# A change to a kernel

A Trainium2 kernel in raw Bass. Each change is traced through the code before it is run; then its result is given, and at the end why.

## The inputs

From the reference program:

~~~python
D_MODEL = 1024
BATCH = 1
SEQ = 512
DEPTH = 1
DEC_BATCH = 8
DEC_SEQ = 1
PAST_LEN = 1024
PAGE_SIZE = 128
HEAD_DIM = 64
POOL_WINDOWS = (2, 4, 8, 16)
POOL_WIDTH = D_MODEL // 4
POOL_GROUP = POOL_WIDTH // len(POOL_WINDOWS)
POOL_STATE = max(POOL_WINDOWS) - 1
NSA_WIDTH = D_MODEL // 2
NSA_HEADS = NSA_WIDTH // HEAD_DIM
NSA_KV_HEADS = 2
NSA_REP = NSA_HEADS // NSA_KV_HEADS
N_BRANCH = 3
CMP_BLOCK = 32
CMP_STRIDE = 16
CMP_HIDDEN = 2 * HEAD_DIM
SEL_BLOCK = 64
SEL_TOPK = 16
CMP_PER_SEL = SEL_BLOCK // CMP_STRIDE
WINDOW = 512
FORCE_BONUS = 1000.0
MEM_LEN = 256
MEM_WIDTH = D_MODEL - POOL_WIDTH - NSA_WIDTH
MEM_HEADS = 4
MEM_HEAD_DIM = MEM_WIDTH // MEM_HEADS
ROPE_DIM = HEAD_DIM // 4
ROPE_THETA = 500000.0
N_EXPERT_GROUPS = 4
EXPERTS_PER_GROUP = 8
TOP_K_INNER = 2
EXPERT_FF = 512
Q_BLOCK = 128
N_KV_SLOTS = 4
NSA_KV_WIDTH = N_BRANCH * 2 * NSA_KV_HEADS * HEAD_DIM
GATE_WIDTH = NSA_HEADS * N_BRANCH
EPS = 1e-6
~~~

The reference program's inputs, by name, type and shape:

~~~text
x_prompt: float32 [1, 512, 1024]
x_sample: float32 [8, 1, 1024]
cache_kv: float32 [1, 80, 128, 4, 2, 64]
cache_win: float32 [1, 8, 512, 2, 2, 64]
state_pool: float32 [1, 8, 15, 256]
cache_mem_kv: float32 [1, 8, 256, 2, 4, 64]
page_table: int32 [8, 8]
mem_prompt: float32 [1, 256, 1024]
g_attn: float32 [1, 1024]
w_in: float32 [1, 1024, 1816]
g_q: float32 [1, 64]
g_k: float32 [1, 3, 64]
pe_cmp: float32 [1, 2, 32, 64]
w_cmp1: float32 [1, 2, 2048, 128]
w_cmp2: float32 [1, 2, 128, 64]
w_pool: float32 [1, 4, 64, 64]
s_pool: float32 [1, 256]
g_mem: float32 [1, 1024]
w_mem_kv: float32 [1, 1024, 512]
g_mq: float32 [1, 64]
g_mk: float32 [1, 64]
g_mix: float32 [1, 1024]
w_out: float32 [1, 1024, 1024]
g_ffn: float32 [1, 1024]
w_router1: float32 [1, 1024, 4]
b_router1: float32 [1, 4]
w_router2: float32 [1, 1024, 4, 8]
b_router2: float32 [1, 4, 8]
w_gate: float32 [1, 4, 8, 1024, 512]
w_up: float32 [1, 4, 8, 1024, 512]
w_down: float32 [1, 4, 8, 512, 1024]
~~~

## The kernel

This version passes the check below. Parts that the changes do not touch are left out, as marked.

~~~python
from contextlib import ExitStack
import concourse.bass as bass
from concourse import mybir
F32 = mybir.dt.float32
BF16 = mybir.dt.bfloat16
I32 = mybir.dt.int32
U32 = mybir.dt.uint32
ALU = mybir.AluOpType
ACT = mybir.ActivationFunctionType
AX = mybir.AxisListType
P = 128
D = 1024
KD = D // P
# ... lines 14 to 41 left out
NEXP = 32
FF = 512
KF = FF // P
CAP = 64
# ... lines 46 to 48 left out
QMAX = (NTOK - 1) // CAP
UNIT = KD * FF
# ... lines 51 to 66 left out
C_EI = C_E8 + 8
C_TOK = C_EI + 64
C_CAP = C_TOK + TILES + 1
# ... lines 70 to 102 left out
        before = ((tout + P - tin < win) & (tout + P - tin > 0)) / np.float32(win)
# ... lines 104 to 133 left out
    def then(self, ins):
        self.n += 1
        ins.then_inc(self.sem, 1)
        self.eng.wait_ge(self.sem, self.n)
class Kernel:
# ... lines 139 to 142 left out
    def sb(self, name, shape, dt=F32, stack=None):
        return (stack or self.stack).enter_context(self.nc.sbuf_tensor(name, shape, dt))
    def sem(self, name, stack):
        self.n_sems += 1
        s = self.nc.alloc_semaphore(f"{name}_{self.n_sems}")
# ... lines 148 to 150 left out
    def close(self, stage):
        stage.close()
        self.nc.clear_and_free_semaphores(self.stage_sems)
        self.nc.all_engine_barrier()
        self.stage_sems = []
# ... lines 156 to 163 left out
    def project(self):
        nc, I, O = self.nc, self.ins, self.outs
        st = ExitStack()
# ... lines 167 to 181 left out
        S = lambda n: self.sem(n, st)
# ... lines 183 to 254 left out
        def gpsimd(pool):
            pool.wait_ge(win_in, 64)
            src = I["cache_win"].rearrange("(b n) c -> b (n c)", b=NB)
            dst = O["win_s"].rearrange("(b n) c -> b (n c)", b=NB)
            w = (T - 1) * 256
            pool.dma_start(dst[:, 0:w].rearrange("b (a n) -> b a n", a=7), src[:, 256:256 + w].rearrange("b (a n) -> b a n", a=7)).then_inc(self.moved, 16)
            src = I["state_pool"].rearrange("(b n) c -> b (n c)", b=NB)
            dst = O["pool_s"].rearrange("(b n) c -> b (n c)", b=NB)
            pool.dma_start(dst[:, 0:(STATE - 1) * 256], src[:, 256:STATE * 256]).then_inc(self.moved, 16)
# ... lines 264 to 316 left out
        def scalar(act):
            def root(t):
                act.wait_ge(ms_ready, t + 1)
                nc.scalar.activation(stat[0:rows[t], t, 2:3], stat[0:rows[t], t, 1:2], ACT.Sqrt).then_inc(rms_ready, 1)
            def roots(t):
                n = groups(t)[1]
                act.wait_ge(gms_ready, t + 1)
                nc.scalar.activation(gstat[0:rows[t], t, 0:n], gstat[0:rows[t], t, 0:n], ACT.Sqrt).then_inc(grms_ready, 1)
            def take_x(t):
                act.wait_ge(xT_in_psum, t + 1)
                if t >= 2:
                    act.wait_ge(z_in_psum, done(t - 1))
                nc.scalar.copy(xT[:, t % 2, :, 0:rows[t]], pt[:, :, 0:rows[t]]).then_inc(xT_ready, 1)
            root(0)
            root(1)
            take_x(0)
            for t in range(n_items):
                r = rows[t]
                if t + 1 < n_items:
                    take_x(t + 1)
                if t + 2 < n_items:
                    root(t + 2)
                for a in range(chunks[t]):
                    act.wait_ge(z_in_psum, done(t) + a + 1)
                    dst = memz[:, t, :] if t < first else z[0:r, t - first, a * ZC:(a + 1) * ZC]
                    nc.scalar.copy(dst, in_psum(t, a)).then_inc(z_ready, 1)
                act.wait_ge(z_ready, done(t + 1))
                at, n = groups(t)
                if t >= 2:
                    act.wait_ge(z_done, t - 1)
                nc.scalar.activation(junk[0:r, t % 2, 0:n * HD], zt(t)[0:r, at:at + n * HD], ACT.Square).then_inc(sq_ready, 1)
                roots(t)
        def tensor(pe):
            def turn(t):
                r = rows[t]
                pe.wait_ge(xn_ready, t + 1)
                if t >= 1:
                    pe.wait_ge(xT_ready, t)
                for k in range(KD):
                    ins = nc.tensor.transpose(pt[:, k, 0:r], xn[0:r, t % 2, k:D:KD], self.c(C_ID, r, r))
                ins.then_inc(xT_in_psum, 1)
            def bank_free(t, a):
                if t == first and a < 2:
                    pe.wait_ge(z_ready, a + 1)
                if t > first:
                    pe.wait_ge(z_ready, done(t - 1) + a + 1)
            def product(t, a, k):
                r = rows[t]
                rhs = w_in[k][:, a * ZC:(a + 1) * ZC] if t >= first else w_mem[:, k, :]
                ins = nc.tensor.matmul(in_psum(t, a), xT[:, t % 2, k, 0:r], rhs, start=(k == 0), stop=(k == KD - 1))
                if k == KD - 1:
                    ins.then_inc(z_in_psum, 1)
            pe.wait_ge(consts_in, 16)
            turn(0)
            for t in range(n_items):
                if t + 1 < n_items:
                    turn(t + 1)
                pe.wait_ge(xT_ready, t + 1)
                if t == 0:
                    pe.wait_ge(wmem_in, 16)
                if t == first or t == sample:
                    for a in range(4):
                        bank_free(t, a)
                    for k in range(KD):
                        if t == first and k % 2 == 0:
                            pe.wait_ge(win_in, 16 * (k // 2 + 1))
                        for a in range(4):
                            product(t, a, k)
                else:
                    for a in range(chunks[t]):
                        bank_free(t, a)
                        for k in range(KD):
                            product(t, a, k)
        st.close()
# ... lines 391 to 406 left out
    def stream(self):
        nc, I, O = self.nc, self.ins, self.outs
        st = ExitStack()
        S = lambda n: self.sem(n, st)
# ... lines 411 to 413 left out
        xk, KsT, KwT, KmT, gxk, _, xv, gxv, _, Q, Qm, w2, w2pad, imp, scb, sst, kTn, gat, g64, hbias, zb, _, winK, memK = self.front_parts(
# ... lines 415 to 439 left out
        ps, z = self.ps, self.z
# ... lines 441 to 452 left out
        def half_free(eng, i):
            eng.wait_ge(sorted_, i + 1)
            eng.wait_ge(vs_ready, sum(s < NB for s, _ in HALVES[:i + 1]))
# ... lines 456 to 599 left out
        def sync(sp):
            sp.wait_ge(self.turned_x, N_ITEMS)
            sp.dma_start(w2[:, :, :], I["w_cmp2"].rearrange("q p n -> p q n")).then_inc(w_in_, 16)
            for i in range(4, len(HALVES)):
                half_free(sp, i - 4)
                if HALVES[i][0] == NB:
                    sp.wait_ge(self.stored, 16 * (2 + 4 * TILES + 5 + 1))
                self.load_half(sp, i)
            srcw = I["cache_win"].rearrange("(b p j) c -> b p j c", b=NB, j=4)
            srcm = I["cache_mem"].rearrange("(b p j) c -> b p j c", b=NB, j=2)
            for b in range(NB):
                sp.dma_start(Vw[:, b, :, :], srcw[b, :, :, 128:256]).then_inc(v_in, 16)
            for u in range(2):
                half_free(sp, len(HALVES) - 2 + u)
                for b in range(4):
                    sp.dma_start(Vm[u][:, b, :, :], srcm[4 * u + b, :, :, 256:512]).then_inc(v_in, 16)
# ... lines 616 to 875 left out
        st.close()
        return sync, gpsimd, vector, scalar, tensor
    def project_and_stream(self, st):
        project, stream = self.project(), self.stream()
        block = st.enter_context(self.nc.Block("project_and_stream"))
        @block.vector
        def _(dve):
            project[2](dve)
            stream[2](dve)
        @block.sync
        def _(sp):
            project[0](sp)
            stream[0](sp)
        @block.gpsimd
        def _(pool):
            project[1](pool)
            stream[1](pool)
        @block.scalar
        def _(act):
            project[3](act)
            stream[3](act)
        @block.tensor
        def _(pe):
            project[4](pe)
            stream[4](pe)
        self.close(st)
# ... lines 902 to 927 left out
        I = self.ins
# ... lines 929 to 939 left out
    def attend(self):
        nc, I, O = self.nc, self.ins, self.outs
        st = ExitStack()
        S = lambda n: self.sem(n, st)
        ps, z = self.ps, self.z
# ... lines 945 to 994 left out
        before_u = {u: last_of[(t - (1 if kind in ("sel", "win") else 2), kind)] for u, (t, kind, _) in enumerate(units) if t >= (1 if kind in ("sel", "win") else 2)}
# ... lines 996 to 1011 left out
        def sync(sp):
            sp.dma_start(self.bands, I["bands"]).then_inc(self.bands_in, 16)
            for j in range(2):
                sp.dma_start(mz[:, j, :], O["mem_p"][j * P:(j + 1) * P, :]).then_inc(mz_in, 16)
            self.load_mix(sp)
        def gpsimd(pool):
            def square(a):
                pool.wait_ge(ssq_in_psum, a + 1)
                if a == 0:
                    pool.wait_ge(os_out, 1)
                    pool.wait_ge(ys_out, 1)
                    nc.gpsimd.tensor_tensor(sqT[:, :, 0:NB], mT[:, :, T:NTOK], mT[:, :, T:NTOK], ALU.mult).then_inc(squared, 1)
                else:
                    t = a - 1
                    pool.wait_ge(o_out, t + 1)
                    m = mT[:, 2:KD, t * P:t * P + P]
                    nc.gpsimd.tensor_tensor(sqT[:, 2:KD, :], m, m, ALU.mult).then_inc(squared, 1)
            for v in range(NV):
                if v == 5:
                    square(0)
                for t in after_end(2, v):
                    square(t + 1)
            square(TILES)
        def tensor(pe):
            for n, (srcs, _) in enumerate(pre):
# ... lines 1037 to 1405 left out
        return st, (sync, gpsimd, vector, scalar, tensor)
    def mix(self):
        nc, I, O = self.nc, self.ins, self.outs
        st = ExitStack()
        S = lambda n: self.sem(n, st)
        ps = self.ps
# ... lines 1412 to 1419 left out
        room, at = self.front[:, 4 * D + KD * NTOK:], 0
# ... lines 1421 to 1436 left out
        def sync(sp):
            sp.wait_ge(valued, NV)
            for i in range(2, NT):
                t = OUT_ORDER[i]
                sp.dma_start(xin[i][0:ROWS[t], :], I["x"][t * P:t * P + ROWS[t], :]).then_inc(x_in[i], 16)
            between = [(6, 7), (0, 1), (2,), (10,), (3,)]
            for i, t in enumerate(OUT_ORDER):
                r = ROWS[t]
                if i == 2:
                    sp.wait_ge(normed, TILES + 1)
                if i == 3:
                    sp.wait_ge(stored[1], 32)
                if i == NT - 1:
                    sp.wait_ge(h_in_psum, hcount[i])
                for u in between[i]:
                    self.load_unit(sp, u)
                sp.wait_ge(hn_ready, i + 1)
                sp.dma_start(self.hn_dram[t * P:t * P + r, :], hn[0:r, i % 2, :]).then_inc(stored[i % 2], 16)
                sp.dma_start(O["y"][t * P:t * P + r, :], h[i][0:r, :]).then_inc(stored[i % 2], 16)
            for u in (4, 9):
                self.load_unit(sp, u)
            sp.wait_ge(stored[0], 32 * ((NT + 1) // 2))
            sp.wait_ge(stored[1], 32 * (NT // 2))
            sp.wait_ge(l_in_psum, NT)
            self.load_unit(sp, 8)
            sp.wait_ge(l_out, NT)
            self.load_unit(sp, 5)
        def gpsimd(pool):
            pool.wait_ge(valued, NV)
            nc.gpsimd.memset(both[:, :, :], 0.0).then_inc(cleared, 1)
            nc.gpsimd.memset(lg[:, :, :], 0.0).then_inc(cleared, 1)
            pool.wait_ge(table_ready, 1)
            pool.wait_ge(stored[0], 32 * ((NT + 1) // 2))
            pool.wait_ge(stored[1], 32 * (NT // 2))
            pool.wait_ge(l_in_psum, NT)
            for p in range(2):
                self.gather(pool, p)
        def tensor(pe, last_ssq):
# ... lines 1475 to 1514 left out
            def stay_awake(n):
                for _ in range(n):
# ... lines 1517 to 1555 left out
        def scalar(act):
            def route(i):
                r = ROWS[OUT_ORDER[i]]
                act.wait_ge(hT_in_psum, i + 1)
                if i >= 2:
                    act.wait_ge(l_in_psum, i - 1)
                nc.scalar.copy(hT[:, i % 2, :, 0:r], ps[:, 4:6, :].rearrange("p a (k t) -> p (a k) t", t=P)[:, :, 0:r]).then_inc(hT_ready, 1)
            for i, t in enumerate(OUT_ORDER):
                r = ROWS[t]
                if t == TILES:
                    act.wait_ge(h_in_psum, hcount[i])
                    for a in range(4):
                        ins = nc.scalar.copy(spread[0:r, 256 * a:256 * a + 256], ps[32 * a:32 * a + r, 2 * (i % 2), 0:256])
                    ins.then_inc(h_copied, 1)
                if i >= 1:
                    route(i - 1)
                act.wait_ge(hms, i + 1)
                nc.scalar.activation(sq[0:r, 1:2], sq[0:r, 0:1], ACT.Sqrt).then_inc(hroot, 1)
            route(NT - 1)
            act.wait_ge(lclear, 1)
            nc.scalar.activation(ro[:, :, 0:5], ro[:, :, 0:5], ACT.Exp).then_inc(lexp, 1)
        def vector(dve, late_scales):
# ... lines 1578 to 1652 left out
            ch.then(nc.vector.scalar_tensor_tensor(f(40, 8), f(24, 8), NEG, f(16, 8), ALU.mult, ALU.add))
            first_top(f(32, 8), f(40, 8), C_E8, 8, f(52, 2))
            nc.vector.tensor_tensor(f(4, 1), f(52, 1), f(50, 1), ALU.subtract).then_inc(lclear, 1)
            for k in range(2):
                ins = nc.vector.tensor_tensor(one[:, :, k, :].rearrange("p t (g e) -> p t g e", g=4), f(8, 4).unsqueeze(3).broadcast_to([P, NT, 4, 8]),
                                              f(24 + 8 * k, 8).unsqueeze(2).broadcast_to([P, NT, 4, 8]), ALU.mult)
            ch.then(ins)
            nc.vector.tensor_tensor(both[:, 0:TILES, :], one[:, 0:TILES, 0, :], one[:, 0:TILES, 1, :], ALU.add)
            nc.vector.tensor_tensor(both[0:NB, TILES, :], one[0:NB, TILES, 0, :], one[0:NB, TILES, 1, :], ALU.add).then_inc(pair_ready, 1)
            each = lambda a: a.broadcast_to([P, NT, 2, NEXP])
            one3, prod3 = (a.rearrange("p t k e -> p (t k) e") for a in (one, prod))
            for k in range(2):
                nc.vector.scalar_tensor_tensor(hot_tok[:, :, k, :], self.c(C_TOK, NT).unsqueeze(2).broadcast_to([P, NT, NEXP]), -float(FAR), one[:, :, k, :], ALU.add, ALU.mult)
            dve.wait_ge(cnt_in_psum, 1)
            ch.then(nc.vector.tensor_tensor(prod, one, each(ps[:, 7, 0:NT * NEXP].rearrange("p (t e) -> p t e", t=NT).unsqueeze(2)), ALU.mult))
            ch.then(nc.vector.tensor_reduce(rank, prod3, AX.X, ALU.add))
            nc.vector.tensor_tensor(slot_hot, rank.unsqueeze(2).broadcast_to([P, 2 * NT, CAP]),
                                    self.c(C_EI, CAP).unsqueeze(1).broadcast_to([P, 2 * NT, CAP]), ALU.is_equal).then_inc(hot_ready, 1)
            dve.wait_ge(lexp, 1)
            ch.then(nc.vector.tensor_reduce(f(54, 1), f(0, 4), AX.X, ALU.add))
            ch.then(nc.vector.tensor_scalar(f(55, 1), f(4, 1), 1.0, None, ALU.add))
            ch.then(nc.vector.tensor_tensor(f(54, 1), f(54, 1), f(55, 1), ALU.mult))
            ch.then(nc.vector.reciprocal(pw[:, :, 0:1], f(54, 1)))
            ch.then(nc.vector.tensor_tensor(pw[:, :, 1:2], pw[:, :, 0:1], f(4, 1), ALU.mult))
            nc.vector.tensor_tensor(hot_w, one, each(pw.unsqueeze(3)), ALU.mult).then_inc(hot_w_ready, 1)
            dve.wait_ge(table_in_psum, 1)
            ch.then(nc.vector.tensor_scalar(row, ps[:, 0, 0:NEXP], float(FAR), self.c(C_LAST, 1), ALU.add, ALU.min))
            for a in range(2):
                half = slice(CAP * a, CAP * a + CAP)
                ins = nc.vector.tensor_copy(self.pairs[half, :], row[half, a:NEXP:2])
            ins.then_inc(table_ready, 1)
            nc.vector.tensor_scalar(self.halves[:, 0:NEXP], row, 2.0, self.c(C_HALF, 1), ALU.mult, ALU.add)
            dve.wait_ge(tot_in_psum, 1)
            ch.then(nc.vector.tensor_copy(total, ps[:, 6, 64:64 + NEXP]))
            ch.then(nc.vector.tensor_tensor(many.rearrange("p (e q) -> p e q", q=QMAX), total[0:1, :].unsqueeze(2).broadcast_to([1, NEXP, QMAX]),
                                            self.c(C_CAP, QMAX, 1).unsqueeze(1).broadcast_to([1, NEXP, QMAX]), ALU.is_gt))
            ch.then(nc.vector.tensor_reduce(f(60, 1)[0:1, 0, :], many, AX.X, ALU.add))
            nc.vector.tensor_copy(self.n_over[:, :], f(60, 1)[0:1, 0, :])
# ... lines 1691 to 1721 stand in the diff
        return self.units[u % RING][h].rearrange("p (j d) -> p j d", d=D)
    def load_unit(self, sp, u, parts=(0, 1)):
        n, m = u // 3, u % 3
        if m < 2:
            src = self.ins[("w_gate", "w_up")[m]].rearrange("(e p k) f -> e p k f", p=P, k=KD)[n]
            for j in parts:
                sp.dma_start(self.gate_or_up(u, j), src[:, 4 * j:4 * j + 4, :]).then_inc(self.unit_in[j][u % RING], 16)
        else:
            src = self.ins["w_down"].rearrange("(e h p j) d -> e p h j d", h=2, p=P, j=KF // 2)[n]
            for j in parts:
                sp.dma_start(self.down_half(u, j), src[:, j, :, :]).then_inc(self.unit_in[j][u % RING], 16)
    def gather(self, pool, p):
        pool.indirect_dma_start(out=self.xg[:, p % 2, :], out_offset=None, in_=self.hn_dram,
                                in_offset=bass.IndirectOffsetOnAxis(ap=self.pairs[:, p:p + 1].bitcast(U32), axis=0),
                                bounds_check=NTOK - 1, oob_is_err=False).then_inc(self.xg_in[p % 2], 16)
    def experts(self):
        nc, I, O = self.nc, self.ins, self.outs
        st = ExitStack()
        S = lambda n: self.sem(n, st)
        ps, xg, xg_in, unit_in = self.ps, self.xg, self.xg_in, self.unit_in
        FH = FF // 2
        _, _, xT, gc, hh, yb = self.front_parts((UNIT, UNIT, 4 * KD * CAP, 2 * FH, 2 * FH, D))
        hT = self.c(C_CAUS, KF * CAP)
        xT = xT.rearrange("p (j k s) -> p j k s", j=2, k=KD)
        gc, hh, yb = (a.rearrange("p (j n) -> p j n", j=2) for a in (gc, hh, yb))
        hT = hT.rearrange("p (k s) -> p k s", k=KF // 2)
        (x_turned, xT_ready, gate_done, up_done, ge_ready, hh_ready, h_turned, hT_ready, y_in_psum, y_copied, y_out, steps) = (
            S(n) for n in ("x_turned", "xTe_ready", "gate_done", "up_done", "ge_ready", "hh_ready",
                           "h_turned", "hTe_ready", "ye_in_psum", "y_copied", "y_out", "experts_dve"))
        rows = O["y"].rearrange("n (a d) -> (n a) d", a=2)
        NU = 3 * NEXP
        first_half = S("first_half")
        uses = [(0, 0), (0, 1)] + [(n + d, m) for n in range(NEXP) for d, m in ((1, 0), (1, 1), (0, 2)) if n + d < NEXP]
        place = {3 * n + m: i for i, (n, m) in enumerate(uses)}
        (tile_free, o_w_in, o_xg_in, o_x_turned, o_xT, o_gate_up, o_ge, o_a1, o_hh, o_h_turned, o_hT, o_y_psum, o_y_ready, o_y_out) = (
            S(n) for n in ("tile_free", "o_w_in", "o_xg_in", "o_x_turned", "o_xT", "o_gate_up", "o_ge", "o_a1",
                           "o_hh", "o_h_turned", "o_hT", "o_y_psum", "o_y_ready", "o_y_out"))
        o_hot_ready, o_table_in_psum, o_tables_ready = (S(n) for n in ("o_hot_ready", "o_table_in_psum", "o_tables_ready"))
        NT = TILES + 1
        o_sizes = [2 * NT * NEXP, 2 * NT * CAP, 4 * NT * NOVER, NEXP * QMAX, 3 * NEXP, 60, NOVER, NOVER * NEXP]
        o_prod, o_slot_hot, o_tile_hot, o_many, o_scan, o_place, o_row, o_last = (self.w_b[:, sum(o_sizes[:j]):sum(o_sizes[:j + 1])] for j in range(8))
        o_slot_hot = o_slot_hot.rearrange("p (n s) -> p n s", s=CAP)
        o_tile_hot = o_tile_hot.rearrange("p (n m s) -> p n m s", m=2, s=NOVER)
        o_x = xT[:, 0, 0:4, :].rearrange("p k s -> p (k s)").rearrange("p (k s) -> p k s", s=CAP)
        def needed(eng):
            return eng.If(eng.value_load(self.n_over[0:1, 0:1], min_val=0, max_val=NOVER) > 0)
        def scatter(pool, n, slot, sem):
# ... lines 1769 to 1777 stand in the diff
                n, m = (u - RING) // 3, (u - RING) % 3
                sp.wait_ge(first_half, place[u - RING] + 1)
                self.load_unit(sp, u, (0,))
                sp.wait_ge((gate_done, up_done, y_in_psum)[m], 2 * n + 2)
                self.load_unit(sp, u, (1,))
            with needed(sp):
                sp.wait_ge(y_in_psum, 2 * NEXP)
                vg, vu = (I[w].rearrange("(e p k) f -> e p k f", p=P, k=KD) for w in ("w_gate", "w_up"))
                vd = I["w_down"].rearrange("(e h p j) d -> e p h j d", h=2, p=P, j=KF // 2)
                with sp.Fori(0, NOVER) as j:
                    sp.wait_ge(tile_free, j + 1)
                    e = sp.value_load(self.over_e[0:1, bass.ds(j, 1)], min_val=0, max_val=NEXP - 1)
# ... lines 1790 to 1797 stand in the diff
                if n % 2 == 0 and n // 2 + 3 < NEXP // 2:
                    pool.wait_ge(x_turned, n + 4)
                    self.gather(pool, n // 2 + 3)
                pool.wait_ge(y_copied, n + 1)
                if n >= 1:
                    pool.wait_ge(y_out, 16 * n)
                scatter(pool, n, n % 2, y_out)
            pool.wait_ge(self.moved, 32)
            pool.wait_ge(y_out, 16 * NEXP)
            with needed(pool):
                pool.wait_ge(x_turned, NEXP)
                pool.wait_ge(y_copied, NEXP)
                pool.wait_ge(o_tables_ready, 1)
                pool.sem_inc(tile_free, 1)
                for j in range(NOVER):
                    n = NEXP + j
                    pool.indirect_dma_start(out=xg[0:CAP, 0, :], out_offset=None, in_=self.hn_dram,
                                            in_offset=bass.IndirectOffsetOnAxis(ap=self.over_rows[:, j:j + 1].bitcast(U32), axis=0),
                                            bounds_check=NTOK - 1, oob_is_err=False).then_inc(o_xg_in, 16)
                    pool.wait_ge(o_y_ready, j + 1)
# ... lines 1818 to 1825 stand in the diff
                for k in range(chunks):
                    dst, src = ps[:, out, m * k:m * k + m], rows[:, k:w:chunks]
                    if k == 0:
                        ins = nc.tensor.matmul(dst, src, ident, start=True, stop=True)
                    else:
                        ins = nc.tensor.transpose(dst, src, ident)
                return ins
            def arrived(u, half):
                pe.wait_ge(unit_in[half][u % RING], 16 * (u // RING + 1))
            def gate_up(n):
                pe.wait_ge(xT_ready, n // 2 * 2 + 2)
                slot = n % 2
                for m, bank, done in ((0, slot, gate_done), (1, 2 + slot, up_done)):
                    w = [self.gate_or_up(3 * n + m, j) for j in range(2)]
                    for k in range(KD):
                        if k % 4 == 0:
                            arrived(3 * n + m, k // 4)
                        for h in range(2):
                            ins = nc.tensor.matmul(ps[h * CAP:h * CAP + CAP, bank, 0:FH], xT[:, n // 2 % 2, k, CAP * slot:CAP * slot + CAP], w[k // 4][:, k % 4, h * FH:h * FH + FH],
                                                   start=(k == 0), stop=(k == KD - 1))
                            if k == KD - 1:
                                ins.then_inc(done, 1)
                        if k == KD // 2 - 1:
                            ins.then_inc(first_half, 1)
            def turn_x(p, half):
                if half == 0:
                    pe.wait_ge(xg_in[p % 2], 16 * (p // 2 + 1))
                if 2 * p + half >= 1:
                    pe.wait_ge(xT_ready, 2 * p + half)
                for k in range(4 * half, 4 * half + 4):
                    ins = nc.tensor.transpose(ps[:, 4, P * (k % 4):P * (k % 4) + P], xg[:, p % 2, k:D:KD], self.consts[:, C_ID:C_ID + P])
                ins.then_inc(x_turned, 1)
            def down(n):
                pe.wait_ge(hT_ready, n + 1)
                wd = [self.down_half(3 * n + 2, h) for h in range(2)]
# ... lines 1861 to 1877 left out
            turn_x(0, 1)
            for n in range(NEXP):
                gate_up(n)
                if n + 2 < NEXP:
                    turn_x(n // 2 + 1, n % 2)
                if n >= 1:
                    down(n - 1)
                turn_h(n)
            down(NEXP - 1)
            with needed(pe):
                pe.wait_ge(y_copied, NEXP)
                pe.wait_ge(o_hot_ready, 1)
                for n in range(2 * NT):
                    r = ROWS[n // 2]
                    for a in range(2):
                        ins = nc.tensor.matmul(ps[CAP * a:CAP * a + CAP, 0, 0:2 * NOVER], o_slot_hot[0:r, n, :], o_tile_hot[0:r, n, :, :].rearrange("p m s -> p (m s)"),
                                               start=(n == 0), stop=(n == 2 * NT - 1))
                ins.then_inc(o_table_in_psum, 1)
                with pe.Fori(0, NOVER) as j:
                    pe.wait_ge(o_xg_in, j * 16 + 16)
                    turn(4, xg[0:CAP, 0, :], KD).then_inc(o_x_turned, 1)
                    pe.wait_ge(o_xT, j + 1)
                    pe.wait_ge(o_w_in, j * 48 + 48)
                    for u in range(2):
                        for k in range(KD):
                            for h in range(2):
                                ins = nc.tensor.matmul(ps[h * CAP:h * CAP + CAP, 2 * u, 0:FH], o_x[:, k, :], self.gate_or_up(u, k // 4)[:, k % 4, h * FH:h * FH + FH],
                                                       start=(k == 0), stop=(k == KD - 1))
                    ins.then_inc(o_gate_up, 1)
                    pe.wait_ge(o_hh, j + 1)
                    turn(5, hh[:, 0, :], KF // 2).then_inc(o_h_turned, 1)
                    pe.wait_ge(o_hT, j + 1)
                    for k in range(KF):
                        h, i = k // (KF // 2), k % (KF // 2)
                        for a in range(2):
# ... lines 1913 to 1920 stand in the diff
                nc.vector.tensor_copy(xT[:, p % 2, 4 * half:4 * half + 4, :].rearrange("p k s -> p (k s)"), ps[:, 4, :]).then_inc(xT_ready, 1)
            def act_fn(n):
                slot = n % 2
                g, u = ps[0:2 * CAP, slot, 0:FH], ps[0:2 * CAP, 2 + slot, 0:FH]
                dve.wait_ge(ge_ready, n + 1)
                ch.then(nc.vector.scalar_tensor_tensor(gc[:, slot, :], gc[:, slot, :], 1.0, g, ALU.add, ALU.mult))
                dve.wait_ge(up_done, n * 2 + 2)
                nc.vector.tensor_tensor(hh[:, slot, :], gc[:, slot, :], u, ALU.mult).then_inc(hh_ready, 1)
            def take_h(n):
                dve.wait_ge(h_turned, n + 1)
                nc.vector.tensor_copy(hT[:, :, :].rearrange("p k s -> p (k s)"), ps[:, 5, 0:KF * CAP]).then_inc(hT_ready, 1)
            take_x(0, 0)
            take_x(0, 1)
            for n in range(NEXP):
                act_fn(n)
                if n + 2 < NEXP:
                    take_x(n // 2 + 1, n % 2)
                take_h(n)
            with needed(dve):
                dve.wait_ge(y_in_psum, 2 * NEXP)
                one, total, rank, pw, _ = self.kept()
                one3, prod3 = one.rearrange("p t k e -> p (t k) e"), o_prod.rearrange("p (n e) -> p n e", e=NEXP)
                place = o_place.rearrange("p (j n) -> p j n", j=6)
                base, full, tile, slot = (place[:, j, :] for j in range(4))
                experts, steps_of = self.c(C_EI, NEXP), self.c(C_CAP, QMAX)
                over, a, b = (o_scan[:, NEXP * j:NEXP * j + NEXP] for j in range(3))
                many = o_many.rearrange("p (e q) -> p e q", q=QMAX)
                ch.then(nc.vector.tensor_tensor(many, total.unsqueeze(2).broadcast_to([P, NEXP, QMAX]),
                                                steps_of.unsqueeze(1).broadcast_to([P, NEXP, QMAX]), ALU.is_gt))
                ch.then(nc.vector.tensor_reduce(over, many, AX.X, ALU.add))
                ch.then(nc.vector.tensor_copy(a, over))
                d = 1
                while d < NEXP:
                    nc.vector.tensor_copy(b[:, 0:d], a[:, 0:d])
                    ch.then(nc.vector.tensor_tensor(b[:, d:NEXP], a[:, d:NEXP], a[:, 0:NEXP - d], ALU.add))
# ... lines 1956 to 1960 left out
                ch.then(nc.vector.tensor_reduce(o_row[0:1, :], last, AX.X, ALU.add))
                ch.then(nc.vector.tensor_scalar(self.over_e[:, :], o_row[0:1, :], float(NEXP - 1), None, ALU.min))
                ch.then(nc.vector.tensor_tensor(b, a, over, ALU.subtract))
                ch.then(nc.vector.tensor_tensor(prod3, one3, b.unsqueeze(1).broadcast_to([P, 2 * NT, NEXP]), ALU.mult))
                ch.then(nc.vector.tensor_reduce(base, prod3, AX.X, ALU.add))
                many = o_many[:, 0:2 * NT * QMAX].rearrange("p (n q) -> p n q", q=QMAX)
                ch.then(nc.vector.tensor_tensor(many, rank.unsqueeze(2).broadcast_to([P, 2 * NT, QMAX]),
                                                steps_of.unsqueeze(1).broadcast_to([P, 2 * NT, QMAX]), ALU.is_ge))
                ch.then(nc.vector.tensor_reduce(full, many, AX.X, ALU.add))
                ch.then(nc.vector.scalar_tensor_tensor(slot, full, -float(CAP), rank, ALU.mult, ALU.add))
                ch.then(nc.vector.tensor_tensor(tile, full, base, ALU.add))
                ch.then(nc.vector.scalar_tensor_tensor(tile, full, 1.0, tile, ALU.min, ALU.mult))
                ch.then(nc.vector.tensor_tensor(o_slot_hot, slot.unsqueeze(2).broadcast_to([P, 2 * NT, CAP]),
                                                self.c(C_EI, CAP).unsqueeze(1).broadcast_to([P, 2 * NT, CAP]), ALU.is_equal))
                hot, weighted = o_tile_hot[:, :, 0, :], o_tile_hot[:, :, 1, :]
                ch.then(nc.vector.tensor_tensor(hot, tile.unsqueeze(2).broadcast_to([P, 2 * NT, NOVER]),
                                                self.c(C_EI + 1, NOVER).unsqueeze(1).broadcast_to([P, 2 * NT, NOVER]), ALU.is_equal))
                ch.then(nc.vector.tensor_tensor(weighted, hot, pw.rearrange("p t k -> p (t k)").unsqueeze(2).broadcast_to([P, 2 * NT, NOVER]), ALU.mult))
                for k in range(2):
                    ins = nc.vector.scalar_tensor_tensor(hot[:, k:2 * NT:2, :], self.c(C_TOK, NT).unsqueeze(2).broadcast_to([P, NT, NOVER]), -float(FAR), hot[:, k:2 * NT:2, :], ALU.add, ALU.mult)
                ins.then_inc(o_hot_ready, 1)
                dve.wait_ge(o_table_in_psum, 1)
                ch.then(nc.vector.tensor_scalar(o_row, ps[:, 0, 0:NOVER], float(FAR), self.c(C_LAST, 1), ALU.add, ALU.min))
                nc.vector.tensor_copy(self.over_rows[:, :], o_row[0:CAP, :])
                nc.vector.tensor_scalar(self.halves[:, NEXP:NTILE], o_row, 2.0, self.c(C_HALF, 1), ALU.mult, ALU.add)
                nc.vector.tensor_scalar(self.slot_w[:, NEXP:NTILE], ps[:, 0, NOVER:2 * NOVER], 0.5, None, ALU.mult).then_inc(o_tables_ready, 1)
                with dve.Fori(0, NOVER) as j:
                    g, u, v = ps[:, 0, 0:FH], ps[:, 2, 0:FH], gc[:, 0, :]
                    dve.wait_ge(o_x_turned, j + 1)
                    nc.vector.tensor_copy(o_x.rearrange("p k s -> p (k s)"), ps[:, 4, 0:KD * CAP]).then_inc(o_xT, 1)
                    dve.wait_ge(o_gate_up, j + 1)
                    dve.wait_ge(o_ge, j + 1)
                    nc.vector.scalar_tensor_tensor(v, v, 1.0, g, ALU.add, ALU.mult).then_inc(o_a1, 1)
                    dve.wait_ge(o_a1, j + 1)
# ... lines 1995 to 2002 stand in the diff
                    act.wait_ge(hh_ready, n - 1)
                nc.scalar.activation(gc[:, n % 2, :], ps[0:2 * CAP, n % 2, 0:FH], ACT.Tanh, scale=0.5).then_inc(ge_ready, 1)
            def take_y(n):
                act.wait_ge(y_in_psum, n * 2 + 2)
                if n >= 2:
                    act.wait_ge(y_out, 16 * (n - 1))
                nc.scalar.activation(yb[:, n % 2, :], ps[0:2 * CAP, 6 + n % 2, :], ACT.Copy, scale=self.slot_w[:, n:n + 1]).then_inc(y_copied, 1)
            tanh(0)
            for n in range(1, NEXP):
                tanh(n)
                take_y(n - 1)
            take_y(NEXP - 1)
            with needed(act):
                act.wait_ge(y_out, 16 * NEXP)
                with act.Fori(0, NOVER) as j:
                    act.wait_ge(o_gate_up, j + 1)
# ... lines 2019 to 2025 stand in the diff
        with self.stack:
            self.moved = self.sem("moved", self.stack)
            self.pages = sb("pages", [1, NB * NB], I32)
            self.pe_pos = sb("pe_pos", [P, 2, 16])
            self.w_a = sb("w_a", [P, 3 * KD * FF])
            self.w_b = sb("w_b", [P, 3 * KD * FF])
            self.raw = self.w_a[:, 0:8192].rearrange("p (s a b c) -> p s a b c", s=4, a=2, b=2)
            self.w1 = self.w_a[:, 8192:12288].rearrange("p (q l n) -> p q l n", q=2, l=16)
            self.kv_in = [self.sem(f"kv_in{j}", self.stack) for j in range(4)]
            self.unit_in = [[self.sem(f"unit_in{j}_{h}", self.stack) for j in range(RING)] for h in range(2)]
            self.xg_in = [self.sem(f"xg_in{j}", self.stack) for j in range(2)]
            self.pages_in, self.w1_in = self.sem("pages_in", self.stack), self.sem("w1_in", self.stack)
            self.ps = self.stack.enter_context(nc.psum_tensor("ps", [P, 8, 512], F32))
            self.pz = self.ps[:, 0:4, :]
            self.pt = self.ps[:, 4:6, :].rearrange("p a (k t) -> p (a k) t", t=P)
            self.gate_dram = nc.dram_tensor("gate_dram", [NB, 24], F32).ap()
            self.hn_dram = nc.dram_tensor("hn_dram", [NTOK, D], F32).ap()
            self.consts = sb("consts", [P, CW])
            self.pairs = sb("pairs", [P, NEXP // 2], I32)
            self.over_rows = sb("over_rows", [CAP, NOVER], I32)
            self.halves = sb("halves", [P, NTILE], I32)
            self.slot_w = sb("slot_w", [P, NTILE])
            self.xg = sb("xg", [P, 2, D])
            self.over_e = sb("over_e", [1, NOVER], I32)
            self.n_over = sb("n_over", [1, 1], I32)
            self.spare = sb("spare", [P, NSEQ * 192 + 768])
            self.os_buf = self.spare[:, NSEQ * 192:]
            self.o_s = self.os_buf[0:NB, :]
            self.kcv = self.spare[:, 0:NSEQ * 192]
            self.kcT = self.kcv[:, 0:NSEQ * 64].rearrange("p (s n) -> p s n", s=NSEQ)
            self.vc = self.kcv[0:64, NSEQ * 64:].rearrange("p (s n) -> p s n", s=NSEQ)
            room = sb("room", [P, FRONT + (TILES + 1) * ZW])
            self.front = room[:, 0:FRONT]
            self.z = room[:, FRONT:].rearrange("p (t c) -> p t c", c=ZW)
            halves = lambda a: [a[:, 0:HALF], a[:, HALF:UNIT]]
            late = 2 * UNIT + PARTS
            self.units = [halves(w[:, UNIT * j:UNIT * j + UNIT]) for w in (self.w_a, self.w_b) for j in range(3)]
# ... lines 2063 to 2070 stand in the diff
    from concourse.bass_utils import run_bass_kernel_spmd
    f = {k: np.asarray(v) for k, v in inputs.items()}
    heads = [g * R + r for r in range(R) for g in range(G)]
    col = lambda base, unit, order: [base + o * unit + j for o in order for j in range(unit)]
    kv = 768
    order = (list(range(256)) + col(256, HD, heads)
             + [kv + ((br * 2 + 0) * G + g) * HD + j for br in range(3) for g in range(G) for j in range(HD)]
             + list(range(1560, 1816))
             + [kv + ((br * 2 + 1) * G + g) * HD + j for br in range(3) for g in range(G) for j in range(HD)]
             + [1536 + h * 3 + br for br in range(3) for h in heads])
    mixed = list(range(256)) + col(256, HD, heads) + list(range(768, 1024))
    arrays = {
        "consts": constants()[0], "bands": constants()[1],
        "x": np.concatenate([f["x_prompt"][0], f["x_sample"][:, 0]], 0),
        "mem": f["mem_prompt"][0],
        "w_in": f["w_in"][0][:, order],
        "w_mem": f["w_mem_kv"][0],
        "g_rows": np.concatenate([f["g_attn"], f["g_mem"]], 0),
        "g_head": np.concatenate([np.tile(f["g_q"][0], H), np.repeat(f["g_k"][0][:, None], G, 1).reshape(-1),
                                  np.tile(f["g_mq"][0], MH), np.tile(f["g_mk"][0], MH)]),
        "cache_kv": f["cache_kv"][0].reshape(-1, 512),
        "cache_win": f["cache_win"][0].reshape(-1, 256),
        "cache_mem": f["cache_mem_kv"][0].reshape(-1, 512),
        "state_pool": f["state_pool"][0].reshape(-1, 256),
        "page_table": f["page_table"].reshape(1, -1).astype(np.int32),
        "pe": np.ascontiguousarray(f["pe_cmp"][0].reshape(2, 16, 128).transpose(2, 0, 1)),
        "w_cmp1": f["w_cmp1"][0], "w_cmp2": f["w_cmp2"][0],
        "w_pool": f["w_pool"][0].reshape(-1, 64),
        "w_out": f["w_out"][0][mixed],
        "mix_rows": np.concatenate([f["g_mix"][0][mixed], f["g_ffn"][0], f["s_pool"][0], f["b_router1"][0], f["b_router2"][0].reshape(-1)]),
        "w_router": np.concatenate([f["w_router1"][0], f["w_router2"][0].reshape(D, -1)], 1),
        "w_gate": f["w_gate"][0].reshape(-1, FF), "w_up": f["w_up"][0].reshape(-1, FF),
        "w_down": f["w_down"][0].reshape(-1, D),
    }
    shapes = {
# ... lines 2106 to 2120 left out
~~~

## The check

Each version is built for the chip and then run in the instruction-level simulator with its race detector on. The run must end, and the outputs must be finite and agree with the reference within bounds. A version can fail by a data race, a semaphore race, a deadlock, NaN or inf, wrong values, a read of memory that it has not written, or a refusal by the build. The simulator fills memory that was never written with NaN and refuses most reads of bytes that still belong to an earlier tile.

## Change 1, to the kernel above

~~~diff
--- before.py
+++ after.py
@@ -1691,31 +1691,38 @@
             dve.wait_ge(w_table_in_psum, 1)
             nc.vector.tensor_scalar(self.slot_w[:, 0:NEXP], ps[:, 1, 0:NEXP], 0.5, None, ALU.mult)
         return st, (sync, gpsimd, vector, scalar, tensor)
-    def attend_and_mix(self):
+    def attend_to_experts(self):
         self.alloc_mix()
         st_a, attend = self.attend()
         st_m, mix = self.mix()
-        with self.nc.Block("attend_and_mix") as block:
+        st_e, experts = self.experts()
+        with self.nc.Block("attend_to_experts") as block:
             @block.sync
             def _(sp):
                 attend[0](sp)
                 mix[0](sp)
+                experts[0](sp)
             @block.gpsimd
             def _(pool):
                 attend[1](pool)
                 mix[1](pool)
+                experts[1](pool)
             @block.vector
             def _(dve):
                 mix[2](dve, attend[2](dve))
+                experts[2](dve)
             @block.scalar
             def _(act):
                 attend[3](act)
                 mix[3](act)
+                experts[3](act)
             @block.tensor
             def _(pe):
                 mix[4](pe, attend[4](pe))
+                experts[4](pe)
         st_a.close()
-        self.close(st_m)
+        st_m.close()
+        self.close(st_e)
     def gate_or_up(self, u, j):
         return self.units[u % RING][j].rearrange("p (k f) -> p k f", k=KD // 2)
     def down_half(self, u, h):
@@ -1769,9 +1776,7 @@
             pool.indirect_dma_start(out=rows, out_offset=bass.IndirectOffsetOnAxis(ap=self.halves[:, n:n + 1].bitcast(U32), axis=0),
                                     in_=yb[:, slot, :], in_offset=None, bounds_check=2 * NTOK - 1, oob_is_err=False,
                                     compute_op=ALU.add).then_inc(sem, 16)
-        block = st.enter_context(nc.Block("experts"))
-        @block.sync
-        def _(sp):
+        def sync(sp):
             again = [3 * n + m + RING for n, m in uses[:24]]
             again += [u for u in range(RING, NU) if u not in again]
             for u in again:
@@ -1790,8 +1795,7 @@
                     for u, v in enumerate((vg, vu)):
                         sp.dma_start(self.w_a[:, UNIT * u:UNIT * u + UNIT].rearrange("p (k f) -> p k f", k=KD), v[bass.ds(e, 1), :, :, :].rearrange("e p k f -> (e p) k f")).then_inc(o_w_in, 16)
                     sp.dma_start(self.w_a[:, 2 * UNIT:3 * UNIT].rearrange("p (h j d) -> p h j d", h=2, d=D), vd[bass.ds(e, 1), :, :, :, :].rearrange("e p h j d -> (e p) h j d")).then_inc(o_w_in, 16)
-        @block.gpsimd
-        def _(pool):
+        def gpsimd(pool):
             pool.wait_ge(x_turned, 2)
             self.gather(pool, 2)
             for n in range(NEXP):
@@ -1818,8 +1822,7 @@
                     scatter(pool, n, 0, o_y_out)
                     pool.wait_ge(o_y_out, 16 * (j + 1))
                     pool.sem_inc(tile_free, 1)
-        @block.tensor
-        def _(pe):
+        def tensor(pe):
             def turn(out, rows, chunks):
                 m, w = rows.shape
                 ident = self.consts[0:m, C_ID:C_ID + m]
@@ -1913,8 +1916,7 @@
                             ins = nc.tensor.matmul(ps[a * CAP:a * CAP + CAP, 6, :], hT[:, i, h * CAP:h * CAP + CAP], self.down_half(2, h)[:, i, 512 * a:512 * a + 512],
                                                    start=(k == 0), stop=(k == KF - 1))
                     ins.then_inc(o_y_psum, 1)
-        @block.vector
-        def _(dve):
+        def vector(dve):
             ch = Chain(dve, steps)
             def take_x(p, half):
                 dve.wait_ge(x_turned, 2 * p + half + 1)
@@ -1995,8 +1997,7 @@
                     nc.vector.tensor_tensor(hh[:, 0, :], v, u, ALU.mult).then_inc(o_hh, 1)
                     dve.wait_ge(o_h_turned, j + 1)
                     nc.vector.tensor_copy(hT[:, :, :].rearrange("p k s -> p (k s)"), ps[:, 5, 0:KF * CAP]).then_inc(o_hT, 1)
-        @block.scalar
-        def _(act):
+        def scalar(act):
             def tanh(n):
                 act.wait_ge(gate_done, n * 2 + 2)
                 if n >= 2:
@@ -2019,7 +2020,7 @@
                     nc.scalar.activation(gc[:, 0, :], ps[:, 0, 0:FH], ACT.Tanh, scale=0.5).then_inc(o_ge, 1)
                     act.wait_ge(o_y_psum, j + 1)
                     nc.scalar.activation(yb[:, 0, :], ps[:, 6, :], ACT.Copy, scale=self.slot_w[:, bass.ds(j + NEXP, 1)]).then_inc(o_y_ready, 1)
-        self.close(st)
+        return st, (sync, gpsimd, vector, scalar, tensor)
     def run(self):
         nc = self.nc
         sb = self.sb
@@ -2063,8 +2064,7 @@
             self.units += [halves(room[:, at:at + UNIT]) for at in (late + HALF, late + HALF + UNIT, 0, UNIT)]
             self.units.append([self.spare[:, 0:HALF], room[:, late:late + HALF]])
             self.project_and_stream(ExitStack())
-            self.attend_and_mix()
-            self.experts()
+            self.attend_to_experts()
 def kernel(**inputs):
     import numpy as np
     import concourse.bacc as bacc
~~~

### Trace

1. The hunks in order.
   - Hunk 1: `attend_and_mix` becomes `attend_to_experts`. `experts()` is called before the block opens, and each engine runs attend, mix, experts in one block. `st_m.close()` replaces `self.close(st_m)`, and `self.close(st_e)` clears at the end.
   - Hunks 2 to 6: the five decorated bodies of `experts` become plain functions, and its own Block goes.
   - Hunk 7: `self.close(st)` becomes a return of the stack and five functions, in the order sync, gpsimd, vector, scalar, tensor.
   - Hunk 8: `run` makes one call.
   - No operand, shape or count changes. What disappears is the block boundary, the semaphore clear and the all-engine barrier between mix and experts.

2. Indices and setup. The tuple order gives 0 sync, 1 gpsimd, 2 vector, 3 scalar, 4 tensor, and hunk 1 calls `experts[0](sp)` to `experts[4](pe)` the same way. `self.units` is filled in `run` before the call. `vector` assigns its own local `place` while `sync` reads the outer one, as two separate function scopes. `experts` makes no `sb` allocation; its buffers are views of `self.front`, `self.w_b`, `self.consts` and persistent tensors. No SBUF is added.

3. Semaphores. Do three stages fit in the 256 per NeuronCore that the Trainium skill's overview gives, of which some are reserved? `experts` asks for 12 + 1 + 14 + 3 = 30. The persistent ones in `run` are 1 + 4 + 22 + 2 + 2 = 31, taking RING as 11 from the length of `self.units` (6 + 4 + 1). Attend's and mix's lists are left out, so the total cannot be formed. Names carry `n_sems`, so they are distinct. Experts' semaphores are separate allocations and start fresh, so the missing clear does not alter any wait in experts. `unit_in` and `xg_in` are allocated on `self.stack`, and experts already waits on their mix increments: `16 * (u // RING + 1)` is 16 for units 0 to 10.

4. Tensor's first experts work. `turn_x(0, 0)` waits `xg_in[0] >= 16` and writes bank 4. In mix, scalar reads banks 4 and 5: `nc.scalar.copy(hT[...], ps[:, 4:6, :]...)`. Can the last such copy still run? The gather behind `xg_in[0]` is issued after `pool.wait_ge(l_in_psum, NT)` and `table_ready`. The logits of the last tile are made from the `hT` that this copy produces, though the exact PE wait is among the left-out lines. A printed chain also exists: `act` issues `route(NT - 1)` before the Exp that increments `lexp`; vector waits `lexp` before it goes on to `table_ready`; pool waits that. Scalar is strict FIFO, so the copy is finished. Bank 4 is free.

5. Which reads has vector left after `table_ready`? `halves` from `row`, `total` from `ps[:, 6, 64:64 + NEXP]`, and `slot_w` from bank 1. Transposes into bank 4 touch neither bank. `gate_up(0)` writes banks 0 and 2, `gate_up(1)` banks 1 and 3, both after `pe.wait_ge(xT_ready, 2)`. Vector increments `xT_ready` only in `take_x`, queued after all of mix's vector body; the queue is strict FIFO, so the bank 0, 1 and 6 reads precede it. Banks 6 and 7 are first written by `down(0)` and `down(1)`, after `hT_ready >= 1`, later still.

6. xT against mix's scratch. `front_parts` sizes UNIT, UNIT put xT at column 2 * 4096 = 8192, if the parts are laid out in order. Mix's room starts at 4 * 1024 + 8 * NTOK. With NTOK = 520 (512 prompt tokens and 8 samples) that is 8256. So xT (2048 columns, 8192 to 10240) may cover the last 64 columns before the room and part of the room; gc, hh and yb follow up to 12288. Who may still read there when vector runs `take_x(0, 0)`?
   - Tensor: mix's matmuls stand before `turn_x` in its queue, matmuls complete in program order, and vector waits `x_turned >= 1`.
   - Scalar: its final mix instruction is the Exp, and vector waits `lexp`.
   - Pool: its memsets of `both` and `lg` precede the gather on its queue. They increment `cleared`, whose waiter is left out, yet vector writes `both` over the memset, so a wait on it belongs before `pair_ready`.
   - Output DMAs from `hn` and `h[i]`: pool waits `stored[0] >= 96` and `stored[1] >= 64` (NT = 5) before gathering. These are the full totals, so all ten have landed before `xg_in[0]`, hence before `x_turned`.
   - Vector itself: earlier reads precede a later write in one FIFO.

7. gc, hh and yb. `tanh(0)` waits `gate_done >= 2`, which tensor makes after `xT_ready >= 2`. By then mix's vector body, scalar body and PE body are past. hh follows `ge_ready`, and yb follows `y_in_psum`.

8. The causal constants. Experts' `hT = self.c(C_CAUS, KF * CAP)` overwrites constants that attend may read. The first write is `take_h(0)`, after `h_turned >= 1`. That needs `hh_ready`, which needs `ge_ready` from scalar, so scalar and tensor have both left mix. Pool's attend and mix compute also must be finished. FIFO issue alone does not make Pool cores a barrier, a warning the Trainium skill's GPSIMD page states. Pool's squares are consumed through `squared`, and its operands there are `mT`, not constants. The suspicion closes.

9. Small tables across the old barrier.
   - `pairs`: pool has waited `table_ready` before any gather; `gather(pool, 2)` also waits `x_turned >= 2`, after slot 0 of xg has been read by both halves.
   - `halves`: the first scatter waits `y_copied >= 1`. Chain: y_copied, y_in_psum, hT_ready from vector, queued after `halves`.
   - `slot_w`: scalar reads it after `y_in_psum >= 2`, same chain.
   - `n_over`: each `value_load` follows the main loop. Sync has waited `first_half`; pool `y_out` 512; tensor `xT_ready`; scalar `y_in_psum`. Vector reads back its own write through its sequencer, but after `h_turned` 32, whose chain starts at a vector increment completed later than the `n_over` copy.
   - The kept `one`, `total`, `rank`, `pw` are read after the same wait, so the vector read-after-write has a semaphore round trip.

10. DRAM. The accumulate scatter into O["y"] reads and writes rows that mix's sync stored. Pool's waits on 96 and 64 stand in its own queue before it, so the accumulation hazard is closed. Later scatters are serialised: n waits `y_out >= 16 * n`. `hn_dram` reads are behind the same waits.

11. Weight ring. Mix loads 6, 7, 0, 1, 2, 10, 3, 4, 9, 8, 5: all eleven once. Reloads wait `first_half` at the old unit's place plus 1 for half 0, then `gate_done`, `up_done` or `y_in_psum` at 2n + 2 for half 1. The first refill of unit 0's slot (u = 11) waits `first_half >= 1`, raised after `arrived(0, 0)`, so the two loads' increments on one semaphore cannot mix.

12. Deadlock. Each engine finishes its mix body before experts. Vector's last mix waits (`tot_in_psum`, `w_table_in_psum`) come from tensor's mix body, whose last inputs are `hot_w_ready` and earlier. Pool's `table_ready` comes from vector. No mix wait needs an experts increment. In experts, `turn_x(0, 1)` waits `xT_ready >= 1`, given by `take_x(0, 0)`, which needs only `x_turned >= 1`.

13. Close order. `st_a` and `st_m` close, then `self.close(st_e)` clears all stage semaphores after the block has ended. Attend's stack was already closed without its own clear, so the collected list serves several stacks.

14. Weighing. No fault was found. The riskiest new access is vector's write of xT over mix's scratch with no barrier; `dve.wait_ge(x_turned, 2 * p + half + 1)` closes it through `xg_in[0]` and pool's waits on `stored` and `table_ready`. What remains is the unprinted semaphore total and unprinted aliases. The forecast is a pass.

Verdict before the run: it passes the check (chance of passing: 87 in 100).

### Result

The version failed with a data race.

~~~text
RaceCondition: Single-core race (core 0)
WRITE(room) without proper synchronization with prior op READ(room) which is DVE instruction #568, but this WRITE is only synchronized with DVE instructions through #567.
Prior Instruction I-4487 : DVE TensorCopy wait:S[mix_dve_141]>=43 out=[dt.int32@n_over_set:[[1, 1], [1, 1]]] in=[dt.float32@room_set+8496:[[22596, 1], [1, 1]]] 
Current Instruction I-4491 : DVE TensorCopy wait:S[x_turned_164]>=1 out=[dt.float32@room_set+8192:[[22596, 128], [1, 512]]] in=[dt.float32@ps_set+2048:[[4096, 128], [1, 512]]]  update:S[xTe_ready_165]++1
~~~

## Trying a fix

The message names two DVE instructions. #568 (I-4487) is mix's copy into `self.n_over`, reading `f(60, 1)` at room column 8496. I-4491 is `take_x(0, 0)`, writing columns 8192 to 8703 from bank 4, and so over 8496. The last `ch.then`, on the reduce into `f(60, 1)`, orders DVE only through #567; the copy raises nothing. The wait on `x_turned` comes from tensor and does not depend on that copy. Step 6 trusted one FIFO, but the checker does not take DVE queue order as ordering a read before a later overlapping write. `experts[2](dve)`, placed after mix without the block boundary, set it off. A repair must make vector wait for the copy's completion. Wrapping the copy in `ch.then` does so and also orders the later `value_load` of `n_over`.

~~~diff
--- before.py
+++ after.py
@@ -1688,5 +1688,5 @@
                                             self.c(C_CAP, QMAX, 1).unsqueeze(1).broadcast_to([1, NEXP, QMAX]), ALU.is_gt))
             ch.then(nc.vector.tensor_reduce(f(60, 1)[0:1, 0, :], many, AX.X, ALU.add))
-            nc.vector.tensor_copy(self.n_over[:, :], f(60, 1)[0:1, 0, :])
+            ch.then(nc.vector.tensor_copy(self.n_over[:, :], f(60, 1)[0:1, 0, :]))
             dve.wait_ge(w_table_in_psum, 1)
             nc.vector.tensor_scalar(self.slot_w[:, 0:NEXP], ps[:, 1, 0:NEXP], 0.5, None, ALU.mult)
~~~

The copy increments mix's chain semaphore and vector waits for it before `take_x(0, 0)`, so the overwrite follows the read. The chain counts itself and the wait needs no other engine, so no deadlock or new semaphore arises. The remaining unchained `slot_w` copy reads bank 1 and writes no part of room; tensor's later bank write follows `xT_ready`. The risk is another overlap in left-out code that this first race hid. A pass is likely. Chance of passing: 85 in 100.

The patched version passed the check.

The run confirms that a completion wait on the `n_over` copy removes the reported race and that no second fault showed in the check; the patched version was not run on a chip. The patch cures the fault and keeps the single block. It gives up only letting vector go on to its `w_table_in_psum` wait before the copy completes.

## Why change 1 failed

The deciding rule comes from the message: the checker does not take DVE queue order as ordering a later write behind an earlier read. It asks for a semaphore wait or an explicit drain that covers the read, on the same engine too.

In the kernel before change 1, `self.close(st_m)` with its `all_engine_barrier()`, and the block's end, stood between the copy and the first `take_x`.

On a chip, harm is unlikely: vector's queue is in order, and one intervening DVE op (here the `slot_w` operation) removed the read-after-write hazard measured on the Trainium skill's VectorE page. That measurement is not of write-after-read, so it does not fully settle this.

The trace in hindsight. Step 6 found the right overlap but closed its last bullet with "earlier reads precede a later write in one FIFO". It assumed that queue order satisfies the check. The printed code argued otherwise: `Chain.then` makes the vector engine wait on its own semaphore after many of the operations printed for mix's vector body, and the `n_over` copy and the `slot_w` line were the last two without it. The patched version needed that wait on the copy alone. Listing mix's final vector reads against `xT` would have raised the copy's source `f(60, 1)`, whose place in `room` is in left-out lines.

Step 5 asked what vector still reads after `table_ready`, yet compared only PSUM banks: it named `row` without checking its place against `xT`, and left out the `n_over` copy with its SBUF source. Step 14 named the right write, but credited `x_turned`, `stored` and `table_ready`, none of which descends from the copy. The arithmetic in step 6 (8192, 8256, 12288) holds, as do the 30 and 31 semaphores of step 3.

To carry over. When a barrier between two stages is removed and the next stage reuses scratch, list each engine's last reads and writes of that scratch and check that a semaphore wait or an explicit drain covers each of them before the first overlapping write, even on the same engine, as for vector here. The wait may be on the operation's own increment or on one ordered after it.
